# A change to a kernel

A Trainium2 kernel in raw Bass. Each change is traced through the code before it is run; then its result is given, and at the end why.

## The inputs

From the reference program:

~~~python
D_MODEL = 1024
BATCH = 1
SEQ = 2048
DEPTH = 1
DEC_BATCH = 8
DEC_SEQ = 4
PAST_LEN = 16384
PAGE_SIZE = 128
S5_WIDTH = D_MODEL // 2
S5_GROUP = 16
S5_GROUPS = S5_WIDTH // S5_GROUP
S5_STATE = 64
GLA_HEADS = 4
GLA_KEY_WIDTH = D_MODEL // 4
GLA_VAL_WIDTH = D_MODEL // 2
GLA_DK = GLA_KEY_WIDTH // GLA_HEADS
GLA_DV = GLA_VAL_WIDTH // GLA_HEADS
GLA_GATE_RANK = 16
GLA_TAU = 16.0
GLA_CHUNK = 64
D_FF = 4 * D_MODEL
EPS = 1e-6
OFF_U = 0
OFF_Q = OFF_U + S5_WIDTH
OFF_K = OFF_Q + GLA_KEY_WIDTH
OFF_V = OFF_K + GLA_KEY_WIDTH
OFF_R = OFF_V + GLA_VAL_WIDTH
OFF_A = OFF_R + GLA_VAL_WIDTH
OFF_GS = OFF_A + GLA_GATE_RANK
OFF_GG = OFF_GS + D_MODEL
IN_WIDTH = OFF_GG + D_MODEL
kernel_name = "s5_gla_gated_hybrid_step"
_drawn_inputs = setup_inputs
def setup_inputs(seed: int = 0) -> dict:
    key = jax.random.key(seed)
    ks = jax.random.split(key, 32)
    f32 = jnp.float32
    nrm = lambda i, shape, scale: jax.random.normal(ks[i], shape, f32) * scale
    n_idx = jnp.arange(S5_STATE, dtype=f32)[None, :]
    return {
        "x_prompt": nrm(0, (BATCH, SEQ, D_MODEL), 1.0),
        "x_sample": nrm(1, (DEC_BATCH, DEC_SEQ, D_MODEL), 1.0),
        "state_s5_re": nrm(2, (DEC_BATCH, S5_GROUPS, S5_STATE), 1.0),
        "state_s5_im": nrm(3, (DEC_BATCH, S5_GROUPS, S5_STATE), 1.0),
        "state_gla": nrm(4, (DEC_BATCH, GLA_HEADS, GLA_DK, GLA_DV), 0.5),
        "g_mix": 1.0 + nrm(5, (D_MODEL,), 0.02),
        "w_in": nrm(6, (D_MODEL, IN_WIDTH), D_MODEL ** -0.5),
        "lam_re": -0.5 + nrm(7, (S5_GROUPS, S5_STATE), 0.01),
        "lam_im": jnp.pi * n_idx + nrm(8, (S5_GROUPS, S5_STATE), 0.01),
        "log_dt": jax.random.uniform(ks[9], (S5_GROUPS,), f32, math.log(1e-3), math.log(1e-1)),
        "b_re": nrm(10, (S5_GROUPS, S5_STATE, S5_GROUP), (2.0 * S5_GROUP) ** -0.5),
        "b_im": nrm(11, (S5_GROUPS, S5_STATE, S5_GROUP), (2.0 * S5_GROUP) ** -0.5),
        "c_re": nrm(12, (S5_GROUPS, S5_GROUP, S5_STATE), (2.0 * S5_STATE) ** -0.5),
        "c_im": nrm(13, (S5_GROUPS, S5_GROUP, S5_STATE), (2.0 * S5_STATE) ** -0.5),
        "d_skip": nrm(14, (S5_GROUPS, S5_GROUP), 1.0),
        "w_s5_glu": nrm(15, (S5_WIDTH, S5_WIDTH), S5_WIDTH ** -0.5),
        "w_gate_up": nrm(16, (GLA_GATE_RANK, GLA_KEY_WIDTH), GLA_GATE_RANK ** -0.5),
        "b_gate": nrm(17, (GLA_KEY_WIDTH,), 0.01),
        "g_gla_norm": 1.0 + nrm(18, (GLA_DV,), 0.02),
        "w_s5_br": nrm(19, (S5_WIDTH, D_MODEL), S5_WIDTH ** -0.5),
        "w_gla_br": nrm(20, (GLA_VAL_WIDTH, D_MODEL), GLA_VAL_WIDTH ** -0.5),
        "w_out": nrm(21, (D_MODEL, D_MODEL), D_MODEL ** -0.5),
        "g_ffn": 1.0 + nrm(22, (D_MODEL,), 0.02),
        "w_ff1": nrm(23, (D_MODEL, D_FF), D_MODEL ** -0.5),
        "w_ff2": nrm(24, (D_FF, D_MODEL), D_FF ** -0.5),
        "g_final": 1.0 + nrm(25, (D_MODEL,), 0.02),
    }
def setup_inputs(seed=0):
    import zlib
    import numpy as np
    out = dict(_drawn_inputs(seed))
    spreads = {}
    factors = {'lam_re': 4.161, 'b_gate': 8.0, 'g_gla_norm': 8.0, 'g_ffn': 3.249, 'g_final': 2.777}
    for name, (base, spread) in spreads.items():
        noise = np.random.default_rng([zlib.crc32(name.encode()), seed]).standard_normal(out[name].shape)
        drawn = base * np.exp(spread * noise) if base else spread * noise
        out[name] = jnp.asarray(drawn.astype(out[name].dtype))
    for name, factor in factors.items():
        out[name] = (out[name] * factor).astype(out[name].dtype)
    return out
~~~

## The kernel

This version passes the check below. Parts that the changes do not touch are left out, as marked.

~~~python
from contextlib import ExitStack
import concourse.bass as bass
import numpy as np
from concourse import mybir
F32 = mybir.dt.float32
F32R = mybir.dt.float32r
U8 = mybir.dt.uint8
ALU = mybir.AluOpType
ACT = mybir.ActivationFunctionType
P = 128
D_MODEL = 1024
SEQ = 2048
DEC_BATCH, DEC_SEQ = 8, 4
S5_WIDTH, S5_GROUP, S5_GROUPS, S5_STATE = 512, 16, 32, 64
HEADS, DK, DV = 4, 64, 128
# ... lines 16 to 21 left out
DS = DEC_BATCH // HALVES
# ... lines 23 to 26 left out
KT_S = S5_WIDTH // P
WB = 4 * P
RING = 4
RAW = 2
J = 8
PAIRS = S5_GROUPS // 2
NC = TP // J
UC = NC + 2 * DS
YC = NC + DS
EC = NC + 2
C_T, C_PR, C_PI, C_QR, C_QI, C_EC, C_ES = 0, 256, 384, 512, 640, 768, 768 + EC
C_W = 768 + 2 * EC
X_PIECE = 2
CR = 4
C = 128
CHUNKS = TP // C
STEPS = CHUNKS + 1
LEVELS = [64, 32, 16, 8, 4, 2, 1]
NL = len(LEVELS)
DEC_LEVELS = [l for l, s in enumerate(LEVELS) if 2 * s <= DEC_SEQ]
DE_K, DE_Q = NL * 2 * C, (NL + 1) * 2 * C
DE_W = (NL + 2) * 2 * C
IT_A = 0
IT_GLU = IT_A + 6
IT_M1 = IT_GLU + 1
IT_R = IT_M1 + 6
IT_M2 = IT_R + 2
IT_OUT = IT_M2 + 6
IT_FF = IT_OUT + 4
ITERS = IT_FF + 32
FF_GROUPS = D_FF // (4 * P)
GG_ORDER = [2, 3, 4, 5, 6, 7, 0, 1]
JOBS = ([("k", m) for m in range(2)] + [("u", m) for m in range(4)] + [("v", m) for m in range(4)]
        + [("gs", m) for m in range(8)] + [("r", m) for m in range(4)] + [("gg", m) for m in GG_ORDER]
        + [("bg", m) for m in range(5)] + [("glu", m) for m in range(4)] + [("bg", m) for m in range(5, 8)]
        + [("bs", m) for m in range(8)])
JOB = {job: j for j, job in enumerate(JOBS)}
BANK_USES = 3 * len(JOBS) // 2
JOB_AT = {"k": (IT_A * RING + 12, 2, 2), "u": (IT_A * RING, 2, 2), "v": (IT_A * RING + 16, 2, 2),
          "gs": (IT_M1 * RING, 3, 2), "bs": (IT_M1 * RING + 2, 3, 1), "r": (IT_R * RING, 2, 2),
          "gg": (IT_M2 * RING, 3, 2), "bg": (IT_M2 * RING + 2, 3, 1), "glu": (IT_GLU * RING, 1, 1)}
def stored_blocks(job):
    at, step, n = JOB_AT[job[0]]
    return [at + step * job[1] + x for x in range(n)]
LOADS = [IT_A * RING + 8 + x for x in range(4)]
JOB_FIRST = []
for _job in JOBS:
    JOB_FIRST.append(len(LOADS))
    LOADS += stored_blocks(_job)
JOB_FIRST.append(len(LOADS))
LOADS += [IT_OUT * RING + x for x in range(16)]
assert len(LOADS) == IT_FF * RING and sorted(LOADS) == list(range(IT_FF * RING))
HALF_BLOCKS = ITERS * RING
B_JOBS = [("gs", m) for m in range(1, 8)] + [("r", m) for m in range(4)]
B_EACH = 4
C_JOBS = [("gg", m) for m in GG_ORDER[1:]]
def b_block(i):
    return B_JOBS[i // 3], i % 3
def c_blocks(t):
    n = 3 * len(C_JOBS)
    return [(C_JOBS[i // 3], i % 3) for i in range(n * t // PAIRS, n * (t + 1) // PAIRS)]
# ... lines 88 to 93 stand in the diff
A_H, A_H1, A_O, A_Z, A_M = 0, RT, 2 * RT, 3 * RT, 4 * RT
A_G = 5 * RT
A_E, E_W = A_G + 2 * N, 1240
A_END = A_E + E_W
REGIONS = [("h0", A_H, RT), ("h1", A_H1, RT), ("o", A_O, RT), ("z", A_Z, RT), ("m", A_M, RT),
           ("g", A_G, 2 * N), ("e", A_E, E_W)]
X_HI = [A_H, A_Z]
X_LO = [A_H1, A_O]
QKV = [A_Z, A_H1]
WORK = [A_M, A_H]
SIDE = [A_O, A_M]
S_WA, S_WH, S_WL = 0, 1024, 2048
S_LOW, S_GT = 3072, [4112, 0]
S_UP = [5200, 5200 + J * UC]
S_STAGE = [6240, 6240 + N]
S_R3 = 5200
S_DE = [0, DE_W]
S_ATT = 2 * DE_W
S_S0, S_KTM = DE_W, DE_W + 1024
S_Y = 0
S_T, S_W = [4224 + 130 * q for q in range(4)], [4224 + 520 + 130 * q for q in range(2)]
W_R = S5_GROUPS * UC
Q_V = 4 * N
C_SLOT = [C_W * r for r in range(CR)]
E_OS, E_VTS = A_E, A_E + HEADS * DT
E_ST = [A_E + HEADS * DT + 2 * YC * x for x in range(2)]
E_SQ = E_ST[1] + 2 * YC
E_NORM = A_E
E_TH, E_TT, E_SIN, E_SINH, E_COS = (A_E + 144 * x for x in range(5))
E_PRR, E_PIR = A_E + 720, A_E + 848
E_SHIFT = A_E + 976
B_C, B_BB, B_TMP, B_CBD, B_K, B_SKIP = (A_Z + Q_V + x for x in (0, 1024, 1536, 2560, 3584, 2048))
P_STAGE = [A_O, A_Z + Q_V]
T_STAGE = A_M + 4096
ANGLES = 9
SETS = {"q": (1, 1), "gate": (1, 1), "out": (4, 4), "ff": (48, 48)}
SET_BASE, SET_TOTAL = {}, [0, 0]
for _name in SETS:
    SET_BASE[_name] = tuple(SET_TOTAL)
    SET_TOTAL = [a + b for a, b in zip(SET_TOTAL, SETS[_name])]
NORM = [{"x": 0, "ffn": 1, "y": 3}, {"x": 2, "ffn": 4, "y": 5}]
NORM_USED = [{"ffn": 0, "y": 6}, {"ffn": 12}]
SP_X, SP_OG, SP_Z5, SP_O5, SP_MG, SP_H2, SP_ALL = 0, 8, 12, 16, 20, 28, 36
V_MIX, V_FFN, V_FIN, V_BG, V_GLA, V_SEQ = 0, 8, 16, 24, 26, 27
V_ALL = V_SEQ + DS
MAGIC = 12582912.0
PI2_1, PI2_2, PI2_3 = 6.28125, 0.0019350051879882812, 3.019916050e-07
def ff_before(g, part):
    if part == "down":
        return (min(g + 2, FF_GROUPS) if isinstance(g, int) else g + 2), g
    return g, (max(g - 1, 0) if isinstance(g, int) else g - 1)
def ff_set(g, part):
    ups, downs = ff_before(g, part)
    return ups * 2 + downs * 4
def ff_it(g, part):
    ups, downs = ff_before(g, part)
    return ups * 2 + downs * 2
class Arena:
    def __init__(self, tensors):
        self.tensors = tensors
    def find(self, col):
# ... lines 155 to 158 left out
    def __getitem__(self, key):
        rows, span = key
        tensor, start = self.find(span.start)
        return tensor[rows, span.start - start:span.stop - start]
# ... lines 163 to 165 left out
def build(nc, xT, wpack, wa, wgu_d, vec_d, ident_d, masks_d, dmask_d, s5small, b_d, c_d, cbd_d, dcol_d,
          s5dec_d, gladec_d, yT, s5_prompt, gla_prompt, s5_dec_out, gla_dec_out):
    u_dram = nc.dram_tensor("u_scratch", (KT_S, P, J, UC), F32, kind="Internal").ap()
    y_dram = nc.dram_tensor("y_scratch", (KT_S, P, J, YC), F32, kind="Internal").ap()
    c_dram = nc.dram_tensor("s5_constants", (PAIRS, P, C_W), F32, kind="Internal").ap()
    gs_dram = nc.dram_tensor("gate_s5_scratch", (KT_D, P, N), F32, kind="Internal").ap()
    gg_dram = nc.dram_tensor("gate_gla_scratch", (KT_D, P, N), F32, kind="Internal").ap()
    with ExitStack() as ctx:
        slab_at = (nc.sbuf_usable_end - A_END * 4) // 64 * 64
        def regions(kind, dt):
            return Arena([nc.alloc_sbuf_tensor_at(f"{kind}_{name}", [P, width], dt, offset=slab_at + start * 4)
                          for name, start, width in REGIONS])
        fa, ra = regions("f", F32), regions("r", F32R)
        def sb(name, shape, dt=F32):
            return ctx.enter_context(nc.sbuf_tensor(name, shape, dt))
        def sem(name):
            return ctx.enter_context(nc.semaphore(name))
        w_raw = sb("w_raw", [P, RAW, WB])
        w_hi = sb("w_hi", [P, RING, WB], F32R)
        w_lo = sb("w_lo", [P, RING, WB], F32R)
        khT = sb("khT", [P, 256])
        masks = sb("masks", [P, NL * 256 + 512], U8)
        dmask = sb("dmask", [DT, len(DEC_LEVELS) * 32 + 64], U8)
        ident = sb("ident", [P, P])
        ones = sb("ones", [P, P])
        vec = sb("vec", [P, V_ALL])
        wgu = sb("wgu", [RANK, 2 * P])
        dcol = sb("dcol", [P, S5_GROUPS])
        gla_s = sb("gla_s", [P, 2, 2, DV])
        decay = sb("decay", [P, 2, 8])
        s5_carry = sb("s5_carry", [P, 2, PAIRS])
        s5_m8 = sb("s5_m8", [P, PAIRS])
        s5_a4 = sb("s5_a4", [P, 2, PAIRS])
        s5_dec = sb("s5_dec", [P, 2, PAIRS, DS])
        s5_new = sb("s5_new", [P, 2, PAIRS, DS])
        s5_tmp = sb("s5_tmp", [P, 2, PAIRS, DS])
        zero = sb("zero", [P, 1])
        eps = sb("eps", [P, 1])
        sml = sb("s5_small", [P, len(SMALL), PAIRS])
        assert nc.sbuf_base <= slab_at, (nc.sbuf_base, slab_at)
        ps = ctx.enter_context(nc.psum_tensor("ps", [P, 8, 512], F32))
        w_landed = [sem(f"w_landed{s}") for s in range(RAW)]
        w_split = [sem(f"w_split{s}") for s in range(RING)]
        w_used = [sem(f"w_used{s}") for s in range(RING)]
        set_read = [sem("set0_read"), sem("set1_read")]
        dense_done = sem("dense_done")
        dense_read = [sem("dense0_read"), sem("dense1_read")]
        const_landed, s5in_landed, bc_landed, cbd_landed = (sem("const_landed"), sem("s5in_landed"),
                                                            sem("bc_landed"), sem("cbd_landed"))
        masks_landed = sem("masks_landed")
        x_landed = [sem(f"x_landed{n}") for n in range(KT_D // X_PIECE)]
        res_landed, wa_landed = sem("res_landed"), sem("wa_landed")
        ones_ready = sem("ones_ready")
        sq_ready, sq_used, ssum_ready, ms_done = sem("sq_ready"), sem("sq_used"), sem("ssum_ready"), sem("ms_done")
        ms_read, root_ready = sem("ms_read"), sem("root_ready")
        full_ready, hi_ready, split_ready = sem("full_ready"), sem("hi_ready"), sem("split_ready")
        u_pad, u_landed = sem("u_pad"), sem("u_landed")
        u_stored = [sem("u_stored0"), sem("u_stored1")]
        wa_split, low_done, low_ready, gpre_done = sem("wa_split"), sem("low_done"), sem("low_ready"), sem("gpre_done")
        gln_ready, gmin_ready = sem("gln_ready"), sem("gmin_ready")
        dt_ready, trig_in, trig_out = sem("dt_ready"), sem("trig_in"), sem("trig_out")
        q_ready, q_stored, e_ready, e_stored, g_ready = (sem("q_ready"), sem("q_stored"), sem("e_ready"),
                                                         sem("e_stored"), sem("g_ready"))
        tp_done, p_ready, t_ready, tp_stored = sem("tp_done"), sem("p_ready"), sem("t_ready"), sem("tp_stored")
        t_stored = sem("t_stored")
        k_done, k_ready, shift_done = sem("k_done"), sem("k_ready"), sem("shift_done")
# ... lines 232 to 238 stand in the diff
        level_a_done, level_done, att_ready = sem("level_a_done"), sem("level_done"), sem("att_ready")
        o_done, o_read, sup_done, s_ready = sem("o_done"), sem("o_read"), sem("sup_done"), sem("s_ready")
        s0_landed, ktm_ready, s0_ready, s0_stored = sem("s0_landed"), sem("ktm_ready"), sem("s0_ready"), sem("s0_stored")
        silu_ready, osq_ready, gms_done = sem("silu_ready"), sem("osq_ready"), sem("gms_done")
        gms_read, groot_ready = sem("gms_read"), sem("groot_ready")
        gs_stored = [sem("gs_stored0"), sem("gs_stored1")]
        gg_stored = [sem("gg_stored0"), sem("gg_stored1")]
        gg_landed = [sem(f"gg_landed{m}") for m in range(2, KT_D)]
        gs_landed = [sem(f"gs_landed{m}") for m in range(KT_D)]
        gs_ready = sem("gs_ready")
        hidden_full, hidden_hi, hidden_split = sem("hidden_full"), sem("hidden_hi"), sem("hidden_split")
        y_ready, y_stored, end_stored = sem("y_ready"), sem("y_stored"), sem("end_stored")
        def tile(arena, at, k):
            return arena.at(at + k * N, 0, N)
        def ft(at, k=0):
            return tile(fa, at, k)
        def rt(at, k=0):
            return tile(ra, at, k)
        def hf(at, k=0):
            return tile(ra, at, k).bitcast(F32)
        def fv(at, n):
            return fa[:, at:at + n]
        def cols(tile):
            return [tile[:, 0:352], tile[:, 352:N].rearrange("p (b n) -> p b n", b=2)]
        def psum_cols(s):
            return [ps[:, 3 * s, 0:352], ps[:, 3 * s + 1:3 * s + 3, 0:344]]
        def set_count(half, s, stage, n):
            return half * SET_TOTAL[s] + SET_BASE[stage][s] + n
        def block_bank(job, b):
            return 6 + (3 * JOB[job] + b) % 2
        def block_read(half, job, b):
            n = 3 * JOB[job] + b
            return dense_read[n % 2], half * BANK_USES + n // 2 + 1
        def job_used(half, job):
            last = JOB_FIRST[JOB[job] + 1] - 1
            return w_used[last % RING], half * ITERS + last // RING + 1
        def full_count(half, n):
            return half * (SP_ALL - KT_S - KT_D) + n - (KT_S if n > SP_Z5 else 0)
        def small(name, n=1):
            k = SMALL.index(name)
            return sml[:, k:k + n, :] if n > 1 else sml[:, k, :]
        def rows_of(h):
            return slice(64 * (h % 2), 64 * (h % 2) + 64), h // 2
        def r_tile(half, m):
            return ft(WORK[half] + W_R, m) if m < 3 else ft(SIDE[half] + S_R3)
        def r_tile_lo(half, m):
            return rt(WORK[half] + W_R, m) if m < 3 else rt(SIDE[half] + S_R3)
        def qk_chunk(half, first, c, L):
            at = QKV[half] + first * N
            return fa[:, at:at + 2 * N].rearrange("p (t n) -> p t n", t=2)[:, :, c * C:c * C + L]
        def v_chunk(half, c):
            return E_VTS if c == CHUNKS else QKV[half] + Q_V + c * HEADS * DV
        def o_chunk(half, c):
            return E_OS if c == CHUNKS else QKV[half] + Q_V + c * HEADS * C
        def o_head(half, h):
            at = QKV[half] + Q_V
            return fv(at, CHUNKS * HEADS * C).rearrange("p (c n) -> p c n", c=CHUNKS)[:, :, h * C:(h + 1) * C]
        def by_chunk(tile):
            return tile[:, 0:TP].rearrange("p (c n) -> p c n", c=CHUNKS)
        def two(at, L):
            return fv(at, 2 * L).rearrange("p (t n) -> p t n", t=2)
        def levels(dec):
            return DEC_LEVELS if dec else range(NL)
        def sum_bank(n, b):
            return 3 + b if n == NORM[0]["y"] else 6 + b % 2
        consts = [(vec[:, :], vec_d), (ident[:, :], ident_d), (wgu[:, :], wgu_d), (dcol[:, :], dcol_d)]
        mask_floats = [(fv(A_M, NL * 256 + 512), masks_d),
                       (fa[0:DT, A_M + 4096:A_M + 4096 + dmask.shape[1]], dmask_d)]
# ... lines 307 to 314 stand in the diff
                    sp.dma_start(w_raw[:, g % RAW, :], wpack[LOADS[i]]).then_inc(w_landed[g % RAW], 16)
                with sp.Fori(IT_FF, ITERS) as it:
                    for s in range(RING):
                        sp.wait_ge(w_split[(s - RAW) % RING], half * ITERS + it + (1 if s >= RAW else 0))
                        sp.dma_start(w_raw[:, s % RAW, :], wpack[bass.ds(it * RING + s, 1)].rearrange(
                            "o p n -> p (o n)")).then_inc(w_landed[s % RAW], 16)
        @block.gpsimd
        def _(pool):
            pool.memset(zero[:, :], 0.0)
            pool.drain()
            def split(s, n):
                raw = w_raw[:, s % RAW, :]
                pool.wait_ge(w_landed[s % RAW], (n * (RING // RAW) + s // RAW + 1) * 16)
                if not isinstance(n, int):
                    pool.wait_ge(w_used[s], n)
                pool.tensor_tensor(w_hi[:, s, :], raw, zero[:, :].to_broadcast([P, WB]), ALU.subtract)
                pool.drain()
                pool.tensor_tensor(w_lo[:, s, :], raw, w_hi[:, s, :].bitcast(F32), ALU.subtract
                                   ).then_inc(w_split[s], 1)
            for s in range(RING):
                split(s, 0)
            with pool.Fori(1, HALVES * ITERS) as n:
                for s in range(RING):
                    split(s, n)
        @block.tensor
        def _(pe):
            def set_free(half, s, stage, n):
                pe.wait_ge(set_read[s], set_count(half, s, stage, n))
            def three(out, wh, wl, h, l, first, last):
                pe.matmul(out, wh, h, start=first, stop=False)
                pe.matmul(out, wh, l, start=False, stop=False)
                return pe.matmul(out, wl, h, start=False, stop=last)
            def tiles_of(s, k, total, wh, wl, hi, lo):
                for b, (c0, cn) in enumerate(BLK):
                    ins = three(ps[:, 3 * s + b, 0:cn], wh, wl, hi(k)[:, c0:c0 + cn], lo(k)[:, c0:c0 + cn],
                                k == 0, k == total - 1)
                return ins
            def product(s, blocks, hi, lo):
                for n, (place, it) in enumerate(blocks):
                    pe.wait_ge(w_split[place], it + 1)
                    for q in range(4):
                        last = tiles_of(s, 4 * n + q, 4 * len(blocks), w_hi[:, place, q * P:(q + 1) * P],
                                        w_lo[:, place, q * P:(q + 1) * P], hi, lo)
                    last.then_inc(w_used[place], 1)
            def dense(half, job, b, hi, lo):
                j = JOB[job]
                first, end = JOB_FIRST[j], JOB_FIRST[j + 1]
                c0, cn = BLK[b]
                out = ps[:, block_bank(job, b), 0:cn]
                n = 3 * j + b
                pe.wait_ge(dense_read[n % 2], half * BANK_USES + n // 2)
                for x in range(first, end):
                    place = x % RING
                    if b == 0:
                        pe.wait_ge(w_split[place], half * ITERS + x // RING + 1)
                    for q in range(4):
                        k = 4 * (x - first) + q
                        last = three(out, w_hi[:, place, q * P:(q + 1) * P], w_lo[:, place, q * P:(q + 1) * P],
                                     hi(k)[:, c0:c0 + cn], lo(k)[:, c0:c0 + cn], k == 0, k == 4 * (end - first) - 1)
                    if b == len(BLK) - 1:
                        last.then_inc(w_used[place], 1)
# ... lines 376 to 380 left out
            def row_sums(n, squares):
                pe.wait_ge(ssum_ready, n + 1)
                for b, (c0, cn) in enumerate(BLK):
# ... lines 384 to 409 left out
            def s5_kernel():
# ... lines 411 to 413 left out
                for t in range(PAIRS):
                    out = ps[:, 0, 2 * S5_GROUP * t:2 * S5_GROUP * (t + 1)]
                    pe.matmul(out, fv(G_RE + P * t, P), fv(B_CBD + 2 * S5_GROUP * t, 2 * S5_GROUP), start=True, stop=False)
                    last = pe.matmul(out, fv(G_IM + P * t, P), fv(B_CBD + 512 + 2 * S5_GROUP * t, 2 * S5_GROUP),
# ... lines 418 to 427 left out
            def s5_shifts(js):
                pe.wait_ge(k_ready, 1)
                for j in js:
                    if j >= 4:
                        pe.wait_ge(t_ready, j - 3)
                    w0 = S5_GROUP * (J - 1 - j)
                    pe.matmul(ps[:, j % 4, 0:512], fv(E_SHIFT + w0, P), fv(B_K, 512), start=True, stop=True
                              ).then_inc(shift_done, 1)
            def values(half, m):
# ... lines 437 to 439 left out
                elif half == 0 and m == 0:
                    pe.wait_ge(t_ready, J)
# ... lines 442 to 458 left out
            def gla_levels(half, c):
# ... lines 460 to 462 left out
                for l in levels(dec):
                    for h in (0, 2, 1, 3):
                        rows, t = rows_of(h)
                        col, at = l * 128 + t * (L // 2), de + l * 256 + t * L
                        right = fa[rows, at:at + L].rearrange("p (b two s) -> p b two s", two=2, s=LEVELS[l])[:, :, 1, :]
                        last = pe.matmul(ps[0:L, 2 * (col // 512) + h % 2, col % 512:col % 512 + L // 2],
                                         fa[rows, at:at + L], right, start=True, stop=True)
# ... lines 470 to 473 left out
                for h in (0, 2, 1, 3):
                    rows, t = rows_of(h)
                    last = pe.matmul(ps[0:L, 4 + h % 2, t * L:t * L + L], k[rows, t, :], q[rows, t, :],
                                     start=True, stop=True)
                last.then_inc(level_done, 1)
            def gla_sums(half, c):
# ... lines 480 to 483 left out
                for h in range(HEADS):
                    rows, t = rows_of(h)
                    kk = h * DK
                    last = pe.matmul(ps[rows, 5, 256 + t * DV:256 + (t + 1) * DV], khT[:, kk:kk + DK],
                                     fv(vt + h * DV, DV), start=True, stop=True)
                last.then_inc(sup_done, 1)
            def gla_dec_sums(half):
                pe.wait_ge(ktm_ready, half + 1)
                for s in range(DS):
                    for h in range(HEADS):
                        rows, t = rows_of(h)
                        kk, at = SIDE[half] + S_KTM + s * 256 + h * DK, (s * 2 + t) * DV
                        last = pe.matmul(ps[rows, at // 512, at % 512:at % 512 + DV], fa[0:DT, kk:kk + DK],
                                         fa[0:DT, E_VTS + h * DV:E_VTS + (h + 1) * DV], start=True, stop=True)
                last.then_inc(sup_done, 1)
            def gla_outs(half, c):
# ... lines 500 to 507 left out
                for h in range(HEADS):
                    rows, t = rows_of(h)
# ... lines 510 to 513 left out
                    if dec:
                        pe.matmul(ps[:, bank, o0:o0 + L], vr, att, start=True, stop=False, skip_group_check=True)
                        for s in range(DS):
                            s0, a = SIDE[half] + S_S0 + (s * 2 + t) * DV, s * DEC_SEQ
                            last = pe.matmul(ps[:, bank, o0 + a:o0 + a + DEC_SEQ], fa[rows, s0:s0 + DV],
                                             fa[rows, qq + a:qq + a + DEC_SEQ], start=False, stop=(s == DS - 1),
                                             skip_group_check=True)
                    else:
                        pe.matmul(ps[:, bank, o0:o0 + L], gla_s[rows, c % 2, t, :], fa[rows, qq:qq + L],
# ... lines 523 to 525 left out
            def s5_in(half, t):
                r = t % CR
                pe.wait_ge(c_landed[r], (half * (PAIRS // CR) + t // CR + 1) * 16)
# ... lines 529 to 535 left out
            def s5_rows(half, t):
                pe.wait_ge(state_ready, half * PAIRS + t + 1)
                pe.wait_ge(yrow_read, half * PAIRS + max(t - 1, 0))
                at, st = QKV[half] + C_SLOT[t % CR], E_ST[t % 2]
                for g in range(2):
                    out, rows = ps[:, 2 * (t % 2) + g, 0:YC], slice(64 * g, 64 * g + 64)
                    pe.matmul(out, fv(at + C_T + P * g, P), fv(WORK[half] + (t * 2 + g) * UC, YC), start=True, stop=False)
                    pe.matmul(out, fa[rows, at + C_QR:at + C_QR + P], fa[rows, st:st + YC], start=False, stop=False)
                    last = pe.matmul(out, fa[rows, at + C_QI:at + C_QI + P], fa[rows, st + YC:st + 2 * YC],
# ... lines 545 to 568 left out
            def gate_products(half):
# ... lines 570 to 572 left out
                for t in range(2):
                    s = 1 - t
                    set_free(half, s, "gate", 0)
                    for b, (c0, cn) in enumerate(BLK):
# ... lines 577 to 590 left out
            for half in range(HALVES):
# ... lines 592 to 604 left out
                for m in range(1, KT_S):
                    dense_tile(half, ("u", m), x_hi, x_lo)
                if half == 0:
# ... lines 608 to 617 left out
                    s5_shifts(range(4, J))
# ... lines 619 to 645 left out
                pe.wait_ge(u_landed, (half + 1) * 16 * J)
# ... lines 647 to 664 left out
                for m in range(5):
                    dense_tile(half, ("bg", m), og_hi, og_lo)
                pe.wait_ge(split_ready, half * SP_ALL + SP_Z5 + KT_S)
                for m in range(KT_S):
                    dense_tile(half, ("glu", m), z_hi, z_lo)
                for m in range(5, KT_D):
                    dense_tile(half, ("bg", m), og_hi, og_lo)
                pe.wait_ge(split_ready, half * SP_ALL + SP_O5 + KT_S)
                for m in range(KT_D):
                    dense_tile(half, ("bs", m), z_hi, z_lo)
                pe.wait_ge(yrow_read, (half + 1) * PAIRS)
# ... lines 676 to 700 left out
        def _(act):
# ... lines 702 to 707 left out
            def block_done(half, job, b):
                if b < len(BLK) - 1:
                    act.wait_ge(dense_done, half * 2 * len(JOBS) + 2 * JOB[job] + b + 1)
# ... lines 711 to 723 left out
            def norm_root(n, at):
                for b, (c0, cn) in enumerate(BLK):
# ... lines 726 to 740 left out
            def input_load(half):
                for n, landed in enumerate(x_landed):
# ... lines 743 to 755 left out
            def u_tile(half, m):
                at = SIDE[half] + S_UP[m % 2]
                up = fv(at, J * UC).rearrange("p (j c) -> p j c", j=J)
# ... lines 759 to 761 left out
                for b, (c0, cn) in enumerate(BLK):
                    block_done(half, job, b)
                    pn, src = min(cn, TP - c0), ps[:, block_bank(job, b), 0:cn]
                    last = act.activation(up[:, :, c0 // J:(c0 + pn) // J], src[:, 0:pn].rearrange("p (c j) -> p j c", j=J),
                                          ACT.Copy)
                    if pn < cn:
                        dec = src[:, pn:cn].rearrange("p (q j) -> p j q", j=DEC_SEQ)
                        act.activation(up[:, 0:DEC_SEQ, NC:NC + DS], dec, ACT.Copy)
                        last = act.activation(up[:, DEC_SEQ:J, NC + DS:UC], dec, ACT.Copy)
# ... lines 771 to 788 left out
                act.dma_start(u_dram[m].rearrange("p j c -> p (j c)"), fv(at, J * UC)).then_inc(u_stored[m % 2], 16)
# ... lines 790 to 828 left out
            def s5_kernel_out():
                act.wait_ge(t_ready, J)
# ... lines 831 to 839 left out
            def values_out(half, m):
# ... lines 841 to 844 left out
                rows = fv(at, CHUNKS * HEADS * DV).rearrange("p (a c n) -> p a c n", a=2, c=4)[:, :, :, m * DV:(m + 1) * DV]
                for a in range(2):
                    act.activation(rows[:, a], ps[:, bank + a, :].rearrange("p (c n) -> p c n", c=4), ACT.Copy)
# ... lines 848 to 876 left out
                        act.wait_ge(gs_stored[m % 2], (half * 4 + m // 2) * 16)
                evac_block(half, job, b, ft(stage))
                if b == len(BLK) - 1:
                    tile_read(half, job)
                    act.dma_start(gs_dram[m], ft(stage)).then_inc(gs_stored[m % 2], 16)
            def u_by_chunks(half, j):
                if j == 0:
                    if half == 0:
                        act.wait_ge(tp_stored, 32)
                        act.wait_ge(t_stored, 16)
                    else:
                        act.wait_ge(y_stored, half * 16 * KT_D)
                act.dma_start(fv(WORK[half], S5_GROUPS * UC)[j * 16:(j + 1) * 16, :].rearrange("p (g c) -> p g c", c=UC),
                              u_dram.rearrange("m (g h) j c -> j h (m g) c", h=S5_GROUP)[j]).then_inc(u_landed, 16)
            def keys_out(half, c):
                L, n = DT if c == CHUNKS else C, half * STEPS + c
                act.wait_ge(kht_done, n + 1)
                act.wait_ge(sup_done, n)
                act.activation(khT[0:L, :], ps[0:L, 4, 256:512], ACT.Copy).then_inc(kht_ready, 1)
            def outs_read(half, c):
                L, n = DT if c == CHUNKS else C, half * STEPS + c
                act.wait_ge(o_done, n + 1)
                act.activation(fv(o_chunk(half, c), HEADS * L).rearrange("p (t a n) -> p a t n", t=2, a=2),
                               ps[:, 4:6, 256:256 + 2 * L].rearrange("p a (t n) -> p a t n", t=2), ACT.Copy
                               ).then_inc(o_read, 1)
            def gla(half):
                for c in range(CHUNKS):
                    keys_out(half, c)
                    if c:
                        exps(half, c + 1)
                    u_by_chunks(half, c)
                    b_out(half, B_EACH * c)
                    b_out(half, B_EACH * c + 1)
                    b_out(half, B_EACH * c + 2)
                    outs_read(half, c)
                    b_out(half, B_EACH * c + 3)
                act.wait_ge(o_done, half * STEPS + CHUNKS)
                act.dma_start(fv(SIDE[half] + S_S0, DS * 2 * DV), gladec_d[half]).then_inc(s0_landed, 16)
                keys_out(half, CHUNKS)
                b_out(half, B_EACH * CHUNKS)
                outs_read(half, CHUNKS)
            def load_consts(half, t):
                act.dma_start(fv(QKV[half] + C_SLOT[t % CR], C_W), c_dram[t]).then_inc(c_landed[t % CR], 16)
            def squares(half, h):
                if h >= 2:
                    act.wait_ge(full_ready, full_count(half, SP_OG + h - 1))
                act.activation(by_chunk(ft(A_G, h % 2)), o_head(half, h), ACT.Square).then_inc(osq_ready, 1)
            def gla_gate_out(half, m, b):
                job = ("gg", m)
                if m < 2:
                    if b == 0:
                        act.wait_ge(full_ready, full_count(half, SP_OG + 3 + m))
                    evac_block(half, job, b, ft(A_G, m), ACT.Sigmoid)
                    return
                stage = SIDE[half] + S_STAGE[m % 2]
                if b == 0:
                    if m < 4:
                        act.wait_ge(gs_stored[m % 2], (half + 1) * 4 * 16)
                    else:
                        act.wait_ge(gg_stored[m % 2], (half * 3 + m // 2 - 1) * 16)
                evac_block(half, job, b, ft(stage), ACT.Sigmoid)
# ... lines 938 to 951 stand in the diff
                act.wait_ge(level_done, (half + 1) * STEPS)
                act.wait_ge(mul_ready, (half + 1) * STEPS)
                for t in range(CR):
                    load_consts(half, t)
                act.drain()
                act.activation(fv(E_SQ, HEADS * DT), fv(E_OS, HEADS * DT), ACT.Square).then_inc(osq_ready, 1)
                squares(half, 0)
                squares(half, 1)
                for b in range(len(BLK)):
                    gla_gate_out(half, GG_ORDER[0], b)
                act.drain()
                for m in range(HEADS):
                    last = act.activation(r_tile(half, m), r_tile(half, m), ACT.Silu)
                last.then_inc(silu_ready, 1)
                act.wait_ge(s0_ready, half + 1)
                act.dma_start(gla_dec_out[half], fv(SIDE[half] + S_S0, DS * 2 * DV)).then_inc(s0_stored, 16)
                for t in range(PAIRS):
                    act.wait_ge(yrow_done, half * PAIRS + t + 1)
                    if t == CR:
                        act.wait_ge(s0_stored, (half + 1) * 16)
                    act.activation(fv(SIDE[half] + S_Y + t * 2 * YC, 2 * YC).rearrange("p (g c) -> p g c", g=2),
                                   ps[:, 2 * (t % 2):2 * (t % 2) + 2, 0:YC], ACT.Copy).then_inc(yrow_read, 1)
                    if t + CR < PAIRS:
                        load_consts(half, t + CR)
# ... lines 976 to 982 stand in the diff
                        gla_gate_out(half, job[1], b)
                    if t == 0:
                        head_log(half, 0, fv(E_SQ, HEADS * DT), ps[:, 5, 0:HEADS * DT])
                        head_root(fv(E_SQ, HEADS * DT))
                    for h in range(HEADS):
                        if t - NORM_SUM[h] in (0, 1):
                            part = t - NORM_SUM[h]
                            head_log(half, 2 * h + part + 1, ft(A_G, h % 2)[:, 512 * part:512 * (part + 1)], ps[:, 5, :])
                            if part:
                                head_root(ft(A_G, h % 2)[:, 0:TP])
                    for h in range(HEADS):
                        if t == OG_HIGH[h]:
                            act.wait_ge(full_ready, full_count(half, SP_OG + HEADS))
                            act.activation(rt(QKV[half] + Q_V, h), r_tile(half, h), ACT.Copy).then_inc(hi_ready, 1)
                act.wait_ge(s5dec_ready, half + 1)
                act.dma_start(s5_dec_out[half], s5_new[:, :, :, :]).then_inc(s5dec_stored, 16)
            def branches(half):
                y_load(half, KT_S - 1)
                act.wait_ge(*job_used(half, ("gg", GG_ORDER[-1])))
                for s in range(2):
                    act.wait_ge(gg_stored[s], (half + 1) * 3 * 16)
                    act.wait_ge(gs_stored[s], (half + 1) * 4 * 16)
                for m in range(2, KT_D):
                    act.dma_start(ft(X_LO[half], m), gg_dram[m]).then_inc(gg_landed[m - 2], 16)
                for m in range(KT_D):
                    act.dma_start(ft(X_HI[half], m), gs_dram[m]).then_inc(gs_landed[m], 16)
                act.wait_ge(yperm_landed, (half + 1) * 16 * KT_S)
                for m in range(KT_S):
                    z = ft(WORK[half], m)
                    yp = fv(SIDE[half] + S_Y + m * J * YC, J * YC).rearrange("p (j c) -> p j c", j=J)
                    act.activation(z[:, 0:TP].rearrange("p (c j) -> p c j", j=J),
                                   yp[:, :, 0:NC].rearrange("p j c -> p c j"), ACT.Gelu_apprx_tanh)
                    act.activation(z[:, TP:N].rearrange("p (q j) -> p q j", j=DEC_SEQ),
                                   yp[:, 0:DEC_SEQ, NC:YC].rearrange("p j c -> p c j"),
                                   ACT.Gelu_apprx_tanh).then_inc(gelu_ready, 1)
                for m in range(KT_S):
                    act.wait_ge(gelu_ready, half * KT_S + m + 1)
                    act.activation(rt(QKV[half], m), ft(WORK[half], m), ACT.Copy).then_inc(hi_ready, 1)
                def gate(m):
                    act.wait_ge(gs_landed[m], (half + 1) * 16)
                    act.activation(ft(X_HI[half], m), ft(X_HI[half], m), ACT.Sigmoid).then_inc(gs_ready, 1)
                for m in range(KT_S):
                    gate(m)
                for m in range(KT_S):
                    if m < 2:
                        act.wait_ge(*block_read(half, ("bg", 1), 1))
                        act.wait_ge(*block_read(half, ("bg", 1), 2))
                    else:
                        act.wait_ge(full_ready, full_count(half, SP_O5 + m - 1))
                    evac_tile(half, ("glu", m), ft(A_G, m % 2), ACT.Sigmoid)
                act.wait_ge(*job_used(half, ("glu", KT_S - 1)))
                high_parts(half, SP_O5, KT_S, WORK[half], QKV[half])
                for m in range(KT_S, KT_D):
                    gate(m)
                for m in range(KT_D):
                    act.wait_ge(full_ready, full_count(half, SP_MG + m + 1))
                    act.activation(rt(WORK[half], m), ft(X_LO[half], m), ACT.Copy).then_inc(hi_ready, 1)
                    act.dma_start(ft(X_HI[half], m), xT[half, :, m * N:(m + 1) * N]).then_inc(res_landed, 16)
            def out_and_ff(half):
                for k in range(KT_D):
                    act.wait_ge(set_read[k % 2], set_count(half, k % 2, "out", k // 2 + 1))
# ... lines 1044 to 1157 left out
        def _(dve):
# ... lines 1159 to 1162 left out
            def block_done(half, job, b):
                if b < len(BLK) - 1:
                    dve.wait_ge(dense_done, half * 2 * len(JOBS) + 2 * JOB[job] + b + 1)
# ... lines 1166 to 1194 left out
            def trig_angles():
# ... lines 1196 to 1201 left out
                for x in range(1, ANGLES):
                    dve.tensor_scalar(angle(x, E_TH), angle(0, E_TH), float(J << (x - 1)), None, ALU.mult)
# ... lines 1204 to 1227 left out
            def trig():
# ... lines 1229 to 1271 left out
                for q, p4 in enumerate(powers(4)):
                    dve.tensor_copy(s5_a4[:, q, :], p4[:, 0, :])
                for k in range(J):
                    for at, src in ((E_PRR, powers(J - 1 - k)[0]), (E_PIR, powers(J - 1 - k)[1])):
                        dve.tensor_copy(fv(at + k * PAIRS, PAIRS), src[:, 0, :])
                dve.drain()
            def s5_tables():
                def g3(at):
                    return fv(at, 256).rearrange("p (t h) -> p t h", t=PAIRS)
                def over_h(a):
                    return a.unsqueeze(2).to_broadcast([P, PAIRS, S5_GROUP])
# ... lines 1283 to 1288 left out
                q_all = fv(A_M, 4096).rearrange("p (t q j h) -> p t q j h", t=PAIRS, q=2, j=J)
                q_re, q_im = q_all[:, :, 0, :, :], q_all[:, :, 1, :, :]
                tmp = fv(A_M + 4096, 2048).rearrange("p (t j h) -> p t j h", t=PAIRS, j=J)
                wide = [P, PAIRS, J, S5_GROUP]
                p_re, p_im = (x.rearrange("p j t -> p t j").unsqueeze(3).to_broadcast(wide) for x in powers(1, J))
# ... lines 1294 to 1324 left out
                for half_t in range(2):
                    t0, n = 8 * half_t, 8
                    part = [P, n, J, S5_GROUP]
                    g_re, g_im = (fv(A_M + 2048 * q + 1024 * half_t, 1024).rearrange("p (t s h) -> p t s h", t=n, s=J)
                                  for q in range(2))
                    tmp = fv(B_TMP, 1024).rearrange("p (t s h) -> p t s h", t=n, s=J)
                    w_re, w_im = (fv(at, J * PAIRS).rearrange("p (s t) -> p t s", s=J)[:, t0:t0 + n, :].unsqueeze(3)
# ... lines 1332 to 1345 left out
            def s5_kernels():
                def by_group(at):
                    return fv(at, 512).rearrange("p (g h) -> p g h", h=S5_GROUP)
                tt(by_group(B_SKIP), ident[:, P - S5_GROUP:P].unsqueeze(1).to_broadcast([P, S5_GROUPS, S5_GROUP]),
                   dcol[:, :].unsqueeze(2).to_broadcast([P, S5_GROUPS, S5_GROUP]), ALU.mult)
# ... lines 1351 to 1354 left out
                for j in range(J):
                    dve.wait_ge(shift_done, j + 1)
                    out = fv(T_STAGE, PAIRS * 256).rearrange("p (g j h) -> p g j h", g=S5_GROUPS, j=J)[:, :, j, :]
                    dve.tensor_copy(out, ps[:, j % 4, 0:512].rearrange("p (g h) -> p g h", h=S5_GROUP)
# ... lines 1359 to 1462 left out
            def s5_pair(half, t):
                T, W = [SIDE[half] + x for x in S_T], [SIDE[half] + x for x in S_W]
                at, st = QKV[half] + C_SLOT[t % CR], E_ST[t % 2]
# ... lines 1466 to 1493 left out
                for q, op in ((0, ALU.subtract), (1, ALU.add)):
                    tt(s5_carry[:, q, t:t + 1], fv(T[2 * q] + NC, 1), fv(T[2 * q + 1] + NC, 1), op)
                    dve.tensor_copy(fv(st + q * YC + NC, DS), s5_dec[:, q, t, :])
                    last = tt(fv(st + q * YC, NC), fv(T[2 * q], NC), fv(T[2 * q + 1], NC), op)
# ... lines 1498 to 1544 left out
            def branches(half):
                def gla_branch(m):
# ... lines 1547 to 1549 left out
                    for b, (c0, cn) in enumerate(BLK):
                        job = ("bg", m)
# ... lines 1552 to 1558 left out
                for m in range(KT_S):
# ... lines 1560 to 1562 left out
                for m in range(KT_S):
# ... lines 1564 to 1566 left out
                for m in range(KT_S):
# ... lines 1568 to 1570 left out
                for m in range(KT_D):
                    dve.wait_ge(gs_ready, half * KT_D + m + 1)
                    x, y = ft(X_HI[half], m), ft(X_LO[half], m)
                    for b, (c0, cn) in enumerate(BLK):
# ... lines 1575 to 1608 left out
            for half in range(HALVES):
# ... lines 1610 to 1627 left out
                for at in S_UP:
                    up = fv(SIDE[half] + at, J * UC).rearrange("p (j c) -> p j c", j=J)
                    dve.memset(up[:, DEC_SEQ:J, NC:NC + DS], 0.0).then_inc(u_pad, 1)
# ... lines 1631 to 1696 left out
SMALL = (["lam_re", "lam_im", "logdt", "dt", "lr", "lrdt", "mag", "ar", "ai", "t0", "t1", "t2", "t3", "fr", "fi"]
         + ["pr"] + ["pr_"] * J + ["pi"] + ["pi_"] * J)
def lay_out(a):
# ... lines 1700 to 1752 left out
    cbd = np.zeros((2, S5_STATE, 2, PAIRS, 2, S5_GROUP), f)
    cc = c.reshape(2, S5_STATE, 2, PAIRS, S5_GROUP)
    for g in range(2):
        cbd[g, :, :, :, g, :] = cc[g]
    dcol = np.tile(a["d_skip"].T, (J, 1))
# ... lines 1758 to 1772 left out
def kernel(**inputs):
# ... lines 1774 to 1786 left out
    sp = got["s5_prompt"].reshape(2, S5_STATE, 2, PAIRS).transpose(2, 3, 0, 1).reshape(2, 1, S5_GROUPS, S5_STATE)
# ... lines 1788 to 1792 left out
    return tuple(np.ascontiguousarray(v) for v in (y_prompt, y_sample, sp[0], sp[1], gp, sd[0], sd[1], gd))
~~~

## The check

Each version is built for the chip and then run in the instruction-level simulator with its race detector on. The run must end, and the outputs must be finite and agree with the reference within bounds. A version can fail by a data race, a semaphore race, a deadlock, NaN or inf, wrong values, a read of memory that it has not written, or a refusal by the build. The simulator fills memory that was never written with NaN and refuses most reads of bytes that still belong to an earlier tile.

## Change 1, to the kernel above

~~~diff
--- before.py
+++ after.py
@@ -88,6 +88,7 @@
 NORM_PARTS = 1 + 2 * HEADS
 SAMPLE_SCALE = 2
 NORM_SUM = [1, 3, 6, 8]
+Y_STORE_AT = [C_JOBS[3], C_JOBS[5], ("bg", 0), ("bg", 2)]
 SQUARES_AT = {5: 2, 7: 3}
 OG_HIGH = [14, 14, 15, 15]
 RT = 8 * N
@@ -232,7 +233,8 @@
         c_landed = [sem(f"c_landed{s}") for s in range(CR)]
         chunk_in_done, chunk_in_read = sem("chunk_in_done"), sem("chunk_in_read")
         state_ready, yrow_done, yrow_read = sem("state_ready"), sem("yrow_done"), sem("yrow_read")
-        yrow_stored, yperm_landed, gelu_ready = sem("yrow_stored"), sem("yperm_landed"), sem("gelu_ready")
+        yperm_landed, gelu_ready = sem("yperm_landed"), sem("gelu_ready")
+        yrow_stored = [sem(f"yrow_stored{m}") for m in range(KT_S)]
         s5dec_landed, s5dec_ready, s5dec_stored = sem("s5dec_landed"), sem("s5dec_ready"), sem("s5dec_stored")
         diff_ready, exp_ready, mul_ready = sem("diff_ready"), sem("exp_ready"), sem("mul_ready")
         vt_done, vt_ready, kht_done, kht_ready = sem("vt_done"), sem("vt_ready"), sem("kht_done"), sem("kht_ready")
@@ -307,8 +309,17 @@
         block = ctx.enter_context(nc.Block())
         @block.sync
         def _(sp):
+            def y_store(half, m):
+                sp.wait_ge(yrow_read, half * PAIRS + (m + 1) * CR)
+                rows = fv(SIDE[half] + S_Y + m * J * YC, J * YC)
+                for j in range(J):
+                    sp.dma_start(y_dram[m].rearrange("(g h) j c -> j h g c", h=S5_GROUP)[j],
+                                 rows[j * 16:(j + 1) * 16, :].rearrange("p (g c) -> p g c", c=YC)).then_inc(yrow_stored[m], 16)
             for half in range(HALVES):
                 for i in range(IT_FF * RING):
+                    for m, job in enumerate(Y_STORE_AT):
+                        if i == JOB_FIRST[JOB[job]]:
+                            y_store(half, m)
                     g = half * HALF_BLOCKS + i
                     if g >= RAW:
                         sp.wait_ge(w_split[(g - RAW) % RING], (g - RAW) // RING + 1)
@@ -938,14 +949,8 @@
                 if b == len(BLK) - 1:
                     tile_read(half, job)
                     act.dma_start(gg_dram[m], ft(stage)).then_inc(gg_stored[m % 2], 16)
-            def y_store(half, m):
-                act.wait_ge(yrow_read, half * PAIRS + (m + 1) * CR)
-                rows = fv(SIDE[half] + S_Y + m * J * YC, J * YC)
-                for j in range(J):
-                    act.dma_start(y_dram[m].rearrange("(g h) j c -> j h g c", h=S5_GROUP)[j],
-                                  rows[j * 16:(j + 1) * 16, :].rearrange("p (g c) -> p g c", c=YC)).then_inc(yrow_stored, 16)
             def y_load(half, m):
-                act.wait_ge(yrow_stored, (half * KT_S + m + 1) * 16 * J)
+                act.wait_ge(yrow_stored[m], (half + 1) * 16 * J)
                 act.dma_start(fv(SIDE[half] + S_Y + m * J * YC, J * YC), y_dram[m].rearrange("p j c -> p (j c)")
                               ).then_inc(yperm_landed, 16)
             def s5(half):
@@ -976,7 +981,6 @@
                     if t % CR == CR - 1:
                         if t >= CR:
                             y_load(half, t // CR - 1)
-                        y_store(half, t // CR)
                     if t in SQUARES_AT:
                         squares(half, SQUARES_AT[t])
                     for job, b in c_blocks(t):
~~~

### Trace

1. The diff, in its order.
 - Hunk 1 adds `Y_STORE_AT = [C_JOBS[3], C_JOBS[5], ("bg", 0), ("bg", 2)]`, four positions in the load list.
 - Hunk 2 replaces the one semaphore `yrow_stored` by four, one per `m`.
 - Hunk 3 puts `y_store` on the SP queue. Before load `i == JOB_FIRST[JOB[job]]` it waits on `yrow_read` and issues eight DMAs from the `S_Y` rows to `y_dram[m]`.
 - Hunk 4 removes `y_store` from ACT; `y_load` now waits on `yrow_stored[m]` for `(half + 1) * 16 * J`.
 - Hunk 5 drops the call `y_store(half, t // CR)` from ACT's pair loop.

2. Names. `C_JOBS` is defined above the new line, as `GG_ORDER[1:]`: gg 3, 4, 5, 6, 7, 0, 1. `Y_STORE_AT` is therefore gg 6, gg 0, bg 0, bg 2. All are keys of `JOB`, and all are distinct. Every `JOB_FIRST` value lies below `IT_FF * RING`, since the 16 out loads follow the jobs, so each of the four stores is issued exactly once per half. `fv`, `y_dram` and `SIDE` are in scope before the SP body runs.

3. Semaphore supply. The listed declarations come to 125 before the change and 128 after. The Trainium skill's overview gives 256 per core. How many the builder reserves is not printed, but the growth is three.

4. Data of one store. ACT writes `S_Y + t * 2 * YC`, each activation ending in `.then_inc(yrow_read, 1)`. Four values of t make 8 * YC = J * YC columns, and `YC` = 128 + 4 = 132, so block `m` starts at column 1056m. For half 0, m = 0, SP waits for `yrow_read` 4, which is t = 0..3 complete; for m = 3 it waits for 16. For half 1 the first wait is 20. The increment sits on the producing activation, so the reads are ordered across the engines.

5. Count of stores. Eight DMAs of 16 give 128 on `yrow_stored[m]`. `y_load` waits for 128 in half 0 and 256 in half 1. Can a partial mix of DMAs satisfy it? The DMA page warns that issue order is not completion order. Here the wait is for every increment issued so far on that `m`, so all eight must have landed. With one semaphore per `m`, a later `m` cannot fill the count of an earlier one.

6. Could half 1's increments meet half 0's wait? SP issues `y_store(1, m)` only after `yrow_read` reaches 20 or more. ACT raises that in half 1, after passing every half-0 `y_load` wait. The increments are ordered behind the wait, so this closes.

7. Reuse of memory. `y_load(half, m)` overwrites the same SBUF rows that the store read, after waiting for the full count, so the store's read is finished. Half 1's store writes `y_dram[m]` while half 0's load could still be reading it? ACT's `branches(0)` has `act.wait_ge(yperm_landed, (half + 1) * 16 * KT_S)`, that is 64, before any half-1 `yrow_read`. That line closes it.

8. Main question: can SP blocking on `yrow_read` starve the weights that PE needs to produce those rows? `c_blocks` spreads 21 blocks over 16 pairs with 21t // 16: t = 0 takes block 0, t = 3 takes 3 and 4, t = 7 takes 9, t = 9 takes 11 and 12, t = 12 takes 15 and 16, t = 15 takes 19 and 20. gg 6 is blocks 9..11 (first at t = 7), gg 7 is 12..14, gg 0 is 15..17 (first at t = 12), gg 1 is 18..20.
 - Before gg 6's loads, SP waits for rows through t = 3. PE's blocks through t = 3 are 0..4, from gg 3 and gg 4, loaded already.
 - Before gg 0's loads, it waits for rows through t = 7. Blocks through t = 7 end at 9, in gg 6, loaded.
 - Before bg 0's load, it waits for t = 11. Blocks through there end at 14, in gg 7, loaded.
 - Before bg 2's load, it waits for t = 15. All gg weights precede it.

 The left-out PE schedule could run a few dense blocks ahead of the rows; there are several pairs of slack in the first two cases.

9. Does bg need checking, in case PE runs bg 2 before the rows of t = 15? PE's bg uses `og_hi`, written by ACT under `if t == OG_HIGH[h]` with values 14 and 15. ACT does this at t = 15 after its wait on `yrow_done` for t = 15. So the rows of t = 15 are produced before bg's operands exist, and the wait on bg 2 adds no cycle.

10. The reverse direction: ACT waits on `yrow_stored[m]` in its loop, so SP must get to that position without ACT's later work. Let F be gg 6's first load. Each gg job has two loads, the ring has four slots and raw has two. A load x waits for the split of x - 2, whose slot needs the use of x - 6.
 - Store 0 precedes load F. Load F - 1 needs the use of F - 7, gg 2's second block, finished from the job ahead of the `C_JOBS` sequence. ACT waits at t = 7.
 - Store 1 precedes F + 4. Load F + 3 needs the use of F - 3, gg 4's second, whose last dense block is 5, at t = 4. ACT waits at t = 11.
 - Store 2 precedes F + 8. Load F + 7 needs F + 1, gg 6's second, done with block 11 at t = 9. ACT waits at t = 15.
 - Store 3 precedes bg 2 at F + 10, because bg takes one load each. Load F + 9 needs F + 3, gg 7's second, done with block 14 at t = 11. ACT waits in `branches`.

 In each case the needed `yrow_read` (4, 8, 12, 16) is raised before ACT's wait: 4 is before t = 7, 8 is raised at t = 7 itself, 12 at t = 11, 16 at t = 15. In the loop the activation precedes the `y_load` call. ACT's earlier evacuations of blocks 5, 11 and 14 also precede these waits. No cycle.

11. Second half and FF. The SP code is inline Python per half; the `Fori` part and its `w_split` counts are untouched. Weight DMAs keep their own `w_landed[g % RAW]`, so store traffic on the same queue cannot alter those counts. The DMA page allows plain DMAs from SP, and `[16, 32, 132]` to DRAM keeps dim 0 on partitions.

12. Removed waits. The ACT-side `yrow_read` wait before its store goes with the store and is replaced on SP. No other printed line uses `yrow_stored` as a single semaphore. The left-out ranges could hold a use, but nothing printed indicates one.

13. Weighing. The riskiest new access is SP's wait before bg 2, together with ACT's waits on SP. The load distances of steps 8 and 10 close the possible cycles, and the full per-`m` counts with `yperm_landed` close the races. No fault was followed to a failure, so the forecast is a pass, with the unprinted PE schedule as the remaining doubt.

Verdict before the run: it passes the check (chance of passing: 88 in 100).

### Result

The version passed the check. It also gave the right result on a Trainium2 chip.

## Why change 1 passed

A near version failed with a semaphore race:

~~~text
SemaphoreRace: SP (I-224) increments semaphore 171:yrow_stored from 384 to 400 and is not ordered after Activation (I-15928)'s wait for it >= 384, which can be met by SP (I-211) (incremented it to 272), SP (I-212) (incremented it to 288), SP (I-213) (incremented it to 304), SP (I-214) (incremented it to 320), SP (I-215) (incremented it to 336), SP (I-216) (incremented it to 352), SP (I-217) (incremented it to 368), SP (I-218) (incremented it to 384) and also by SP (I-212) (incremented it to 288), SP (I-213) (incremented it to 304), SP (I-214) (incremented it to 320), SP (I-215) (incremented it to 336), SP (I-216) (incremented it to 352), SP (I-217) (incremented it to 368), SP (I-218) (increm [cut]
~~~

From that version to this one:

~~~diff
--- before.py
+++ after.py
@@ -234,5 +234,6 @@
         chunk_in_done, chunk_in_read = sem("chunk_in_done"), sem("chunk_in_read")
         state_ready, yrow_done, yrow_read = sem("state_ready"), sem("yrow_done"), sem("yrow_read")
-        yrow_stored, yperm_landed, gelu_ready = sem("yrow_stored"), sem("yperm_landed"), sem("gelu_ready")
+        yperm_landed, gelu_ready = sem("yperm_landed"), sem("gelu_ready")
+        yrow_stored = [sem(f"yrow_stored{m}") for m in range(KT_S)]
         s5dec_landed, s5dec_ready, s5dec_stored = sem("s5dec_landed"), sem("s5dec_ready"), sem("s5dec_stored")
         diff_ready, exp_ready, mul_ready = sem("diff_ready"), sem("exp_ready"), sem("mul_ready")
@@ -314,5 +315,5 @@
                 for j in range(J):
                     sp.dma_start(y_dram[m].rearrange("(g h) j c -> j h g c", h=S5_GROUP)[j],
-                                 rows[j * 16:(j + 1) * 16, :].rearrange("p (g c) -> p g c", c=YC)).then_inc(yrow_stored, 16)
+                                 rows[j * 16:(j + 1) * 16, :].rearrange("p (g c) -> p g c", c=YC)).then_inc(yrow_stored[m], 16)
             for half in range(HALVES):
                 for i in range(IT_FF * RING):
@@ -950,5 +951,5 @@
                     act.dma_start(gg_dram[m], ft(stage)).then_inc(gg_stored[m % 2], 16)
             def y_load(half, m):
-                act.wait_ge(yrow_stored, (half * KT_S + m + 1) * 16 * J)
+                act.wait_ge(yrow_stored[m], (half + 1) * 16 * J)
                 act.dma_start(fv(SIDE[half] + S_Y + m * J * YC, J * YC), y_dram[m].rearrange("p j c -> p (j c)")
                               ).then_inc(yperm_landed, 16)
~~~

The easiest break is `y_load` on ACT waiting for stores that SP now issues. Nothing makes SP hold the next store until ACT has passed that wait: apart from the `w_split` waits of its weight loads, SP waits only on `yrow_read`, which ACT raises before its `y_load` call. At t = 15 ACT raises it to 16, which releases store 3, and only then reaches `y_load(half, 2)`.

The near version shared one semaphore. Its message names ACT's wait for 384, which is (0 * 4 + 2 + 1) * 128 (half 0, m = 2), and SP (I-224) raising 384 to 400, likely the first DMA of store 3. The rule behind the message: an increment that a wait does not count must be ordered after that wait or after the increments that the wait counts. The DMA page of the Trainium skill gives the hazard: two DMAs in flight on one semaphore can fill each other's count.

`.then_inc(yrow_stored[m], 16)` with `act.wait_ge(yrow_stored[m], (half + 1) * 16 * J)` removes it. The next increments on that semaphore belong to half 1, and SP issues them only after `yrow_read` has passed 16, which ACT raises after all half-0 `y_load` waits.

In the original kernel ACT issued both, calling `y_load(half, t // CR - 1)` before `y_store(half, t // CR)`, so its own order protected the shared semaphore.

The trace in hindsight. The forecast was right. Steps 5 and 6 decided it: one semaphore per `m`, with half 1's increments behind `yrow_read`. Steps 8 and 10 closed the deadlock; their block numbers, load distances and pair indices recount correctly.

Step 11 is false in "`[16, 32, 132]` to DRAM": the slice is 16 rows of J * YC = 1056 columns, split by 132, so the operand is `[16, 8, 132]`. The legality conclusion stands.

Step 9 leans on an unprinted PE wait before `bg`. The doubt about the left-out PE schedule is settled: the simulator run ended, and a chip gave the right result.

To carry over. When DMA stores move to another engine's queue while their completion wait stays behind, check whether the next store's increments are still ordered after that wait or after the increments that it counts; if not, separate semaphores serve only if each one's reuse is ordered.
